# A change to a kernel

A Trainium2 kernel in raw Bass. Each change is traced through the code before it is run; then its result is given, and at the end why.

## The inputs

From the reference program:

~~~python
D_MODEL = 1024
BATCH = 1
SEQ = 512
DEPTH = 1
HEAD_DIM = 128
MIX_WIDTH = D_MODEL
GDN_WIDTH = MIX_WIDTH // 2
RET_WIDTH = MIX_WIDTH - GDN_WIDTH
GDN_HEADS = GDN_WIDTH // HEAD_DIM
RET_HEADS = RET_WIDTH // HEAD_DIM
SHORT_CONV = 4
FFN_CONV = 3
D_FF = ((8 * D_MODEL // 3 + 255) // 256) * 256
CHUNK = 64
RET_ROPE_BASE = 10000.0
EPS = 1e-6
IN_SPLITS = (GDN_WIDTH, GDN_WIDTH, GDN_WIDTH, GDN_WIDTH, GDN_HEADS, GDN_HEADS,
             RET_WIDTH, RET_WIDTH, RET_WIDTH, RET_WIDTH)
IN_COLS = 4 * GDN_WIDTH + 2 * GDN_HEADS + 4 * RET_WIDTH
DEPTH_2 = 2
N_MIXERS = 3
HEAD_DIM_2 = 64
BLOCK = 128
D_FF_2 = 4 * D_MODEL
A_HEADS = D_MODEL // HEAD_DIM_2
A_GROUPS = ((128, 1, 6), (512, 4, 5), (2048, 16, 5))
B_HEADS = D_MODEL // (2 * HEAD_DIM_2)
C_HEADS = D_MODEL // HEAD_DIM_2
C_KV_HEADS = 4
C_GROUP = C_HEADS // C_KV_HEADS
GRID_W = 64
ROPE_THETA = 10000.0
AXIS_ROPE_DIM = HEAD_DIM_2 // 2
NUM_BUCKETS = 32
REL_MAX_DISTANCE = 1024
REL_BIAS_HEADS = A_HEADS
def setup_inputs(seed=0):
    out = dict(first_inputs(seed))
    for name, value in second_inputs(seed + 1).items():
        if name != "x":
            out[name + "_2"] = value
    return out
def setup_inputs(seed=0):
    import zlib
    import numpy as np
    out = dict(_drawn_inputs(seed))
    spreads = {}
    factors = {'gdn_norm_w': 5.841,
     'mlp_norm_w': 3.957,
     'norm_mix_g_2': 4.802,
     'norm_final_g_2': 8.258,
     'b_lambda_2': 5.019,
     'b_subln_g_2': 45.772,
     'norm_mlp_g_2': 3.367}
    for name, (base, spread) in spreads.items():
        noise = np.random.default_rng([zlib.crc32(name.encode()), seed]).standard_normal(out[name].shape)
        drawn = base * np.exp(spread * noise) if base else spread * noise
        out[name] = __import__('jax').numpy.asarray(drawn.astype(out[name].dtype))
    for name, factor in factors.items():
        out[name] = (out[name] * factor).astype(out[name].dtype)
    return out
~~~

## The kernel

This version passes the check below. Parts that the changes do not touch are left out, as marked.

~~~python
import math
from contextlib import ExitStack
import numpy as np
import concourse.bass as bass
from concourse import mybir
F32 = mybir.dt.float32
F32R = mybir.dt.float32r
ALU = mybir.AluOpType
ACT = mybir.ActivationFunctionType
AX_X = mybir.AxisListType.X
P = 128
SEQ = 512
D = 1024
KD = D // P
# ... lines 15 to 35 left out
    half = BUCKETS // 2
# ... lines 37 to 58 left out
    first = np.cumsum([0] + [n for _, n in GROUPS])
# ... lines 60 to 81 left out
        at, n = CONST_AT[name]
# ... lines 83 to 126 left out
PARTS_IN = ((0, 1), (1, 2), (2, 3), (3, 4), (4, 6), (6, 8))
# ... lines 128 to 149 left out
        self.kt, self.upg, self.cols, self.step, self.iters = kt, upg, cols, step, iters
# ... lines 151 to 155 left out
def build(nc, t, out):
# ... lines 157 to 165 left out
    with ctx:
# ... lines 167 to 174 left out
        (scratch_r,) = region(("scratch_r", [P, KD, SEQ], F32R))
        scratch = sb("scratch", [P, KD, SEQ])
# ... lines 177 to 196 left out
        n_hi, n_lo, ff_hi, ff_lo = region(("n_hi", [P, KD, SEQ], F32R), ("n_lo", [P, KD, SEQ], F32R),
# ... lines 198 to 228 left out
        (n_whole,) = region(("whole_behind", [P, 3 * KD, SEQ], F32), ("n_whole", [P, KD, SEQ], F32))[1:]
# ... lines 230 to 251 left out
        N_HI, N_LO, FF_HI, FF_LO = (tiles_of(v) for v in (n_hi, n_lo, ff_hi, ff_lo))
# ... lines 253 to 267 left out
        t_tiles = consts[:, late:late + 8 * SEQ].rearrange("p (k n) -> p k n", n=SEQ)
        EARLY, LATER = slice(0, SEQ // 2), slice(SEQ // 2, SEQ)
        def operand(v, spare, name):
# ... lines 271 to 311 left out
        norm_sq, norm_six, norm_two, norm_r, norm_hi, norm_lo = (
            sem(n) for n in ("norm_sq", "norm_six", "norm_two", "norm_r", "norm_hi", "norm_lo"))
# ... lines 314 to 318 left out
        def at(name):
            if name not in stages:
                stages[name] = sem(name)
            return stages[name]
# ... lines 323 to 336 left out
        p_qkvs, p_o, p_in, p_dn = [], [], [], []
        for layer, (qkv, wo) in enumerate((("a_w_qkv_2", "a_w_o_2"), ("b_w_qkv_2", "b_w_o_2"))):
# ... lines 339 to 348 left out
        for ph in residual_from.values():
            ph.norm = True
        p_qkv = p_qkvs[1]
        A_PAIRS = [(tile, (2 * half, 2 * half + 1)) for tile in range(3) for half in range(2)]
# ... lines 353 to 479 left out
        for n, key in enumerate(ring):
# ... lines 481 to 513 left out
        a_own, d_own = [act_own, 0, 0, 0], [dve_own, 0, 0, 0]
# ... lines 515 to 518 left out
        def own_act(act, ins):
            own(act, ins, a_own)
# ... lines 521 to 531 left out
        NORM = {n: i for i, n in enumerate((0, 1, 2, 4, 5, 6, 7))}
        ADDED = {n: i for i, n in enumerate((0, 1, 4, 5, 6, 7))}
        SPLIT = {0: 0, 1: 1, 2: 2, 4: 3, 5: 4, 6: 5}
        SUMMED = {n: i for i, n in enumerate((0, 1, 2, 3, 4, 5, 6))}
# ... lines 536 to 541 left out
        def sum_low(dve, n, square_sum):
            hi, lo = sum_parts(n)
            dve.wait_ge(at("sum_hi"), SUMMED[n] + 1)
            done(dve, dve.tensor_tensor(lo, square_sum, hi.bitcast(F32), ALU.subtract), at("sum_lo"), SUMMED[n] + 1)
        def residual_part(eng, n, part):
            group_left(eng, residual_from[n], part + 1)
        def done(eng, ins, what, value):
            ins.then_inc(what, 1)
            eng.wait_ge(what, value)
        SMALL = {n: g_small[:, i, :] for i, n in enumerate(
# ... lines 552 to 562 left out
        def chunk_of(tiles, c):
            return tiles[:, :, c * P:(c + 1) * P]
# ... lines 565 to 576 left out
            done(eng, eng.tensor_tensor(proj[:, 16 + h, :], proj[:, 28 + h, :], length_roots("rr", h), ALU.mult), at("rr_scaled"), h + 1)
        def odd_blocks(v, n):
            return v.rearrange("p h (q two b) -> p h q two b", two=2, b=1 << n)[:, :, :, 1, :]
        def quad(b):
            return b[:, :].rearrange("p (h d) -> p h d", h=4)
# ... lines 582 to 627 stand in the diff
                eng.wait_ge(w_used, v - (1 if op[0] == "A" else 0))
            elif u == DOWN:
                if op == "S14":
                    piece_used(eng, m, ("A12", DOWN))
                else:
                    eng.wait_ge(w_used, v - (0 if op == "A22" else 1))
            elif op != "A22":
                piece_used(eng, m, (PIECE_OF_OP[op][-1], u - 1))
        def place(name, u):
            return DOWN_PLACE[name] if u == DOWN else PLACE[name] + (u % 2 if name == "A22" else 0)
        def places(v, op, u):
            n = place(PIECE_OF_OP[op][0], u)
            return v[:, n * SEQ:(n + len(PIECE_OF_OP[op])) * SEQ]
        def raw_piece(m, op, u):
            v = raw[:, unit_index(m, u) % 2, :].rearrange("p (k two n) -> p two k n", two=2, n=GC)
            return {"A1": v[:, :, :, 0:P], "A12": v[:, 1, :, 0:P], "A22": v[:, 1, :, P:GC], "A11": v[:, 0, :, 0:P]}[op]
        def by_rows(v, op=None):
            return v.rearrange("p (two k n) -> p two k n", two=2, n=P) if op == "A1" else v.rearrange("p (k n) -> p k n", n=P)
        def sum_piece(op, u):
            first, n = {"S23": (0, 2), "S14": (2, 2), "S2": (0, 1), "S3": (1, 1), "S1": (2, 1), "S4": (3, 1)}[op]
            return s_parts[u % 2 if u < UNITS else 0][:, first * SEQ:(first + n) * SEQ]
        def source(m, op, u):
            return by_rows(sum_piece(op, u)) if op[0] == "S" else raw_piece(m, op, u)
        def first_row(u):
            return kept_rows[:, u % 2, :]
# ... lines 653 to 659 stand in the diff
            return bank[0:4] if u in (0, 2) else bank[4:8]
        block = ctx.enter_context(nc.Block())
        def weight_loads(sp, ph):
            def round_(it, first):
                for j in range(1 if first else 0, ph.per):
                    g, q = divmod(j, ph.upg)
# ... lines 666 to 677 left out
            begin = 0
            if ph.u0 == 0:
                round_(0, True)
                begin = 1
            if ph.iters - begin == 1:
                round_(begin, False)
            elif ph.iters > begin:
                with sp.Fori(begin, ph.iters) as it:
                    round_(it, False)
        def input_part(eng, i):
            tiles = slice(*PARTS_IN[i])
            eng.dma_start(hT[:, tiles, :], t["x_tiles"][:, tiles, :]).then_inc(x_loaded[i], 16)
# ... lines 690 to 742 left out
        table = t["bias_table"]
        def shifts(row, at0, n):
            return bass.AP(tensor=table.tensor, offset=row * RB_COLS + at0, ap=[[1, P], [1, n]])
# ... lines 746 to 752 left out
        def plain_squares(pool):
            for part, f in enumerate((2, 4, 6)):
                pool.wait_ge(norm_sq, 3 * NORM[2] + 1 + part)
# ... lines 756 to 816 left out
        def project(pe, ph, hi, lo, tiles_ready=None, norm=None, pairs_ready=None, order=range(KD), between=None, begun=0, halved=None, behind_first=None):
# ... lines 818 to 893 left out
            begin = begun
            if tiles_ready:
                round_(0, True)
                begin = 1
# ... lines 898 to 904 left out
        def norm_sums(pe, n):
            b = ring_group(pe, ("norm", n))
            pe.wait_ge(at("sum_lo"), SUMMED[n] + 1)
            hi, lo = sum_parts(n)
# ... lines 909 to 1015 left out
        def head_lengths(pe, name, n):
            hi, lo = length_parts(name, n)
# ... lines 1018 to 1138 left out
        def output(pe, ph, unit, k, hi, lo, ready):
# ... lines 1140 to 1143 left out
            for tile in range(2):
                ins = products(proj_bank[2 * unit + tile], unit, tile, k, hi[k], lo[k], k == 0, k == KD - 1)
                if k == KD - 1:
                    ins.then_inc(w_used if tile else tile0_ready, 1)
        def mlp_tensor(pe, layer, s):
            for quarter in range(4):
                m = 4 * layer + quarter
                if quarter:
                    burst_tensor(pe, m)
                else:
                    project(pe, p_in[m], N_HI, N_LO, (norm_lo, KD * s), (4, 6)[layer])
                if has_down(m):
                    begun_down_tensor(pe, m)
                    block_tensor(pe, m, DOWN)
                    plain_down(pe, m, 3)
                else:
                    project(pe, p_dn[m], FF_HI, FF_LO, pairs_ready=(ff_lo_ready, FF_BEFORE + 4 * m, 2))
        def begun_down_tensor(pe, m):
            ph = p_dn[m]
# ... lines 1163 to 1172 left out
        def plain_down(pe, m, n):
            ph = p_dn[m]
# ... lines 1175 to 1180 left out
        def piece_product(pe, m, piece, b):
            name, u = piece
            n = place(name, u)
            if u < UNITS:
                hi, lo = (operand(v, spare, FACTORS[name]) for v, spare in ((n_hi, ff_hi), (n_lo, ff_lo)))
            else:
                hi, lo = down_operand(FACTORS[name])
                if FACTORS[name][0] == "T":
                    piece_split(pe, m, FACTORS[name], DOWN, "lo")
            for k in range(KD // 2):
                cols = slice(n * SEQ + k * P, n * SEQ + (k + 1) * P)
                nc.tensor.matmul(b, w_hi_flat[:, cols], hi[:, k, :], start=k == 0, stop=False)
                before = nc.tensor.matmul(b, w_hi_flat[:, cols], lo[:, k, :], start=False, stop=False)
                ins = nc.tensor.matmul(b, w_lo_flat[:, cols], hi[:, k, :], start=False, stop=k == KD // 2 - 1)
            ins.then_inc(at("piece_used"), 1)
# ... lines 1196 to 1199 left out
        def block_tensor(pe, m, u):
            x, y, z, w = unit_banks(u)
            g = unit_group(m, u)
            pe.wait_ge(bank_free, g if u == DOWN else g + 1)
            piece_split(pe, m, "A1", u, "lo")
            piece_product(pe, m, ("A11", u), x[:, EARLY])
            piece_product(pe, m, ("A12", u), y[:, EARLY])
            if u == 0:
                pe.wait_ge(bank_free, g + 2)
            piece_split(pe, m, "A22", u, "lo")
            piece_product(pe, m, ("A22", u), z[:, EARLY])
            piece_split(pe, m, "S23", u, "lo")
            piece_product(pe, m, ("S2", u), y[:, LATER])
            piece_product(pe, m, ("S3", u), w[:, EARLY])
            piece_split(pe, m, "S14", u, "lo")
            piece_product(pe, m, ("S1", u), z[:, LATER])
            kept(pe, m, u)
# ... lines 1217 to 1223 stand in the diff
            if group == 0:
                s = 384 - NEAR_CHUNKS[part]
                return v[:, s:s + P]
            return v[:, (3 - part) * P:(4 - part) * P]
# ... lines 1228 to 1231 left out
        def a_parts(n):
            tile, tiles = A_PAIRS[n]
            if tile < 3:
                return [(i, c) for i in tiles for c in NEAR_OF_TILE[i]]
            return [(i, i) for i in tiles]
        def layer_a_tensor(pe):
            ph = p_qkvs[0]
            for step in range(A_STEPS):
# ... lines 1240 to 1243 left out
                if u == 0:
                    k, tile = divmod(step, 2)
# ... lines 1246 to 1277 left out
        def attention_a_parts(pe, step):
            if step in A_SCORES:
# ... lines 1280 to 1287 left out
                for k, (i, c) in enumerate(a_parts(n)):
                    for e, (group, _) in enumerate(a_heads(n)):
# ... lines 1290 to 1315 left out
        def values_staged(pe, r, part):
            if part == 0:
# ... lines 1318 to 1322 left out
        def weighted_values(pe, n):
            tile, tiles = A_PAIRS[n]
# ... lines 1325 to 1342 left out
        def value_products(u, c, k):
            b, wide = proj_bank[c // 2][:, c % 2 * GC:(c % 2 + 1) * GC], slice(k * GC, (k + 1) * GC)
            hi, lo = (n[k][:, c * P:(c + 1) * P] for n in (N_HI, N_LO))
# ... lines 1346 to 1408 left out
        def output_b(pe, unit, k):
# ... lines 1410 to 1415 left out
            for tile in range(2):
# ... lines 1417 to 1419 left out
                elif (unit, k, tile) == (0, 3, 1):
                    ins.then_inc(at("output_begun"), 1)
# ... lines 1422 to 1529 left out
        def split_hi(act, v0, s, it=0, per=0):
# ... lines 1531 to 1536 left out
        def split_lo(dve, v0, s, it=0, per=0):
            cols = unit_cols(v0, per)
            dve.wait_ge(hi_ready, it * per + v0 + 1)
            dve.tensor_tensor(w_lo[:, s, cols], raw[:, s, cols], w_hi[:, s, cols].bitcast(F32), ALU.subtract).then_inc(lo_ready, 1)
# ... lines 1541 to 1549 left out
        def first_split_lo(dve, i):
            dve.wait_ge(hi_ready if i == LAST_IN else at("first_hi"), 1 if i == LAST_IN else i + 1)
            ins = dve.tensor_tensor(w_lo[:, 0, FIRST[i]], raw[:, 0, FIRST[i]], w_hi[:, 0, FIRST[i]].bitcast(F32), ALU.subtract)
# ... lines 1553 to 1565 left out
        def second_split_lo(dve, i):
            dve.wait_ge(hi_ready if i == LAST_SECOND else at("second_hi"), 2 if i == LAST_SECOND else i + 1)
            cols = SECOND_PART[i]
            ins = dve.tensor_tensor(w_lo[:, 1, cols], raw[:, 1, cols], w_hi[:, 1, cols].bitcast(F32), ALU.subtract)
# ... lines 1570 to 1573 left out
        def output_begun_hi(act):
            ph = p_o[1]
            act.wait_ge(w_loaded[0], 16 * (ph.u0 // 2 + 2))
            act.wait_ge(at("output_begun"), 1)
            done(act, act.activation(w_hi[:, 0, SECOND[0]], raw[:, 0, SECOND[0]], ACT.Copy), at("piece_hi"), PIECE_HI_ENDS)
        def output_begun_lo(dve):
            dve.wait_ge(at("piece_hi"), PIECE_HI_ENDS)
            a = SECOND[0]
            done(dve, dve.tensor_tensor(w_lo[:, 0, a], raw[:, 0, a], w_hi[:, 0, a].bitcast(F32), ALU.subtract), at("piece_lo"), PIECE_HI_ENDS)
        def output_split_hi(act, v0, s, it=0, per=0):
            if v0 != p_o[1].u0 + 2:
                split_hi(act, v0, s, it, per)
# ... lines 1586 to 1588 left out
        def output_split_lo(dve, v0, s, it=0, per=0):
# ... lines 1590 to 1594 left out
            done(dve, dve.tensor_tensor(w_lo[:, 0, b], raw[:, 0, b], w_hi[:, 0, b].bitcast(F32), ALU.subtract), lo_ready, v0 + 1)
        def rounds(eng, ph, mine, own_per, split, group, early=None, between=None, leave=False, begun=False):
            def round_(it, ahead, begun=False):
                for g in range(2):
                    for q in range(ph.upg):
                        j = g * ph.upg + q
                        if early and q == ph.upg - 1:
                            early(it, g)
                        if (ahead or j + 2 < ph.per) and not (leave and j == ph.per - 1) and not (begun and j == 0):
                            split(eng, ph.u0 + 2 + j, j % 2, it, ph.per)
                    group(it, g)
                    if between and g == 0:
                        between()
            loop = ph.iters - 1 if ph.norm else ph.iters
            if loop == 1:
                round_(0, True)
            elif loop:
                first = 1 if begun else 0
                if begun:
                    round_(0, True, True)
                with eng.Fori(first, loop) as it:
                    begin = mine[1]
                    mine[1], mine[2], mine[3] = begin - first * own_per, it, own_per
                    round_(it, True)
                    assert mine[1] - begin == own_per - first * own_per
                    mine[1], mine[2], mine[3] = begin + (loop - first) * own_per, 0, 0
# ... lines 1621 to 1623 left out
            else:
                eng.wait_ge(w_used, it * ph.per + ph.u0 + (g + 1) * ph.upg)
            return proj_bank[2 * g + tile]
        def free_group(eng, ins, ph, it, g):
# ... lines 1628 to 1664 stand in the diff
            if op[0] == "S":
                summed(act, m, u, {"S23": 2, "S14": 3}[op])
            else:
                unit_loaded(act, unit_index(m, u))
            places_free(act, m, op, u)
            ins = act.activation(by_rows(places(w_hi_flat, op, u), op), source(m, op, u), ACT.Copy)
            ins.then_inc(hi_ready if op == "A22" else at("piece_hi"), 1)
            piece_split(act, m, op, u, "hi")
        def piece_low(dve, m, op, u):
            piece_split(dve, m, op, u, "hi")
            ins = dve.tensor_tensor(by_rows(places(w_lo_flat, op, u), op), source(m, op, u), by_rows(places(w_hi_flat, op, u), op).bitcast(F32), ALU.subtract)
            ins.then_inc(lo_ready if op == "A22" else at("piece_lo"), 1)
            piece_split(dve, m, op, u, "lo")
        def begun_high(act, m):
            v = p_dn[m].u0
            piece_used(act, m, ("A22", UNITS - 1))
            unit_loaded(act, v)
            done(act, act.activation(w_hi[:, 0, :], raw[:, 0, :], ACT.Copy), hi_ready, v + 1)
        def paired_sums(dve, m, u):
            unit_loaded(dve, unit_index(m, u))
            if u == 1 and m % 4 > 1:
                piece_used(dve, m - 1, ("S3", DOWN))
            v, s = raw[:, unit_index(m, u) % 2, :], s_parts[u % 2 if u < UNITS else 0]
# ... lines 1688 to 1700 stand in the diff
            return v.unsqueeze(1).broadcast_to([P, 2, SEQ // 2])
        def first_taken(dve, m, u):
            kept(dve, m, u)
            piece_used(dve, m, ("S2", u))
            own_dve(dve, dve.tensor_tensor(halves(unit_rows(u)[:, 0, :]), halves(unit_banks(u)[1][:, :]), twice(first_row(u)), ALU.add))
        def third_taken(dve, m, u):
            piece_used(dve, m, ("S3", u))
            own_dve(dve, dve.tensor_tensor(third_row(u), unit_banks(u)[3][:, EARLY], unit_rows(u)[:, 0, LATER], ALU.add))
        def second_taken(dve, m, u):
            piece_used(dve, m, ("S1", u))
            z, row = unit_banks(u)[2], unit_rows(u)[:, 0, LATER]
            own_dve(dve, dve.tensor_tensor(row, z[:, LATER], row, ALU.add))
            own_dve(dve, dve.tensor_tensor(halves(unit_rows(u)[:, 1, :]), halves(z[:, :]), twice(third_row(u)), ALU.add))
        def last_taken(dve, m, u):
            piece_used(dve, m, ("S4", u))
            row = unit_rows(u)[:, 0, LATER]
# ... lines 1717 to 1723 stand in the diff
            row, y = down_rows()[0], unit_banks(u)[1]
            kept(dve, m, u)
            piece_used(dve, m, ("S2", u))
            own_dve(dve, dve.tensor_tensor(third_row(u), y[:, LATER], first_row(u), ALU.add))
            own_dve(dve, dve.tensor_tensor(row, y[:, :], row, ALU.add))
            own_dve(dve, dve.tensor_tensor(halves(row), halves(row), twice(first_row(u)), ALU.add))
        def third_added(dve, m, u):
            piece_used(dve, m, ("S3", u))
            own_dve(dve, dve.tensor_tensor(third_row(u), unit_banks(u)[3][:, EARLY], third_row(u), ALU.add))
        def second_added(dve, m, u):
            piece_used(dve, m, ("S1", u))
            row, below = down_rows()
            z = unit_banks(u)[2]
            own_dve(dve, dve.tensor_tensor(row[:, LATER], z[:, LATER], row[:, LATER], ALU.add))
            own_dve(dve, dve.tensor_tensor(below, z[:, :], below, ALU.add))
            own_dve(dve, dve.tensor_tensor(halves(below), halves(below), twice(third_row(u)), ALU.add))
        def last_added(dve, m, u):
# ... lines 1741 to 1755 stand in the diff
                piece_split(act, m, "S14", UNITS - 1, "lo")
            ins = act.activation(t_high(name), t_whole(scratch, name), ACT.Copy)
            ins.then_inc(at("piece_hi"), 1)
            piece_split(act, m, name, DOWN, "hi")
        def t_split_low(dve, m, name):
            piece_split(dve, m, name, DOWN, "hi")
            ins = dve.tensor_tensor(t_whole(scratch_r, name), t_whole(scratch, name), t_high(name).bitcast(F32), ALU.subtract)
            ins.then_inc(at("piece_lo"), 1)
            piece_split(dve, m, name, DOWN, "lo")
# ... lines 1765 to 1769 left out
        def unit_high(act, m, u):
            done(act, act.activation(ff_hi[:, 2 * u:2 * u + 2, :], unit_rows(u), ACT.Copy), ff_hi_ready, FF_BEFORE - 1 + 4 * m + u + 1)
        def unit_low(dve, m, u):
            dve.wait_ge(ff_hi_ready, FF_BEFORE - 1 + 4 * m + u + 1)
            done(dve, dve.tensor_tensor(ff_lo[:, 2 * u:2 * u + 2, :], unit_rows(u), ff_hi[:, 2 * u:2 * u + 2, :].bitcast(F32), ALU.subtract),
                 ff_lo_ready, FF_BEFORE + 4 * m + u + 1)
        def own_splits(eng, ph, split, between=None):
            for j in range(ph.per - 2):
                split(eng, ph.u0 + (ph.iters - 1) * ph.per + 2 + j, j % 2)
                if between and j == 0:
                    between()
        def next_split(eng, n, split, j):
            ph = residual_from[n]
            split(eng, ph.u0 + ph.iters * ph.per + j, j)
# ... lines 1784 to 1788 left out
        def squared(act, n, part):
            a, b = PARTS[part]
            done(act, act.activation(scratch[:, a:b, :], hT[:, a:b, :], ACT.Square), norm_sq, 3 * NORM[n] + part + 1)
        def norm_scalar(act, n):
# ... lines 1793 to 1798 stand in the diff
                             norm_hi, KD * SPLIT[n] + f + 1)
                squared(act, n, part)
            if n == 0:
                first_inputs_scalar(act)
            else:
                input_part(0)
                own_splits(act, ph, split_hi)
                next_split(act, n, split_hi, 0)
                input_part(1)
                input_part(2)
            if n == 0:
                act.wait_ge(consts_loaded, 16)
                own_act(act, act.activation(ones_r[:, :], ones, ACT.Copy))
                split_hi(act, p_conv.u0 + 2, 0)
            else:
                act.preload_act_table_set("natural_log_exp_and_others")
            if n == 2:
                next_split(act, n, split_hi, 1)
# ... lines 1817 to 1820 left out
                split_hi(act, p_qkvs[0].u0 + 2, 0)
# ... lines 1822 to 1831 left out
            if n:
                next_split(act, n, split_hi, 1)
# ... lines 1834 to 1838 left out
        def first_inputs_scalar(act):
            def high(f):
                act.wait_ge(x_loaded[PART_OF[f]], 16)
                done(act, act.activation(n_hi[:, f, :], hT[:, f, :], ACT.Copy, scale=input_weight(0, f)), norm_hi, f + 1)
            for i, (f, end) in enumerate(PARTS_IN):
# ... lines 1844 to 1853 left out
            for part in range(3):
                squared(act, 0, part)
        def first_inputs_vector(dve):
            def low(f):
                dve.wait_ge(x_loaded[PART_OF[f]], 16)
                dve.wait_ge(norm_hi, f + 1)
                done(dve, dve.scalar_tensor_tensor(n_lo[:, f, :], hT[:, f, :], input_weight(0, f), n_hi[:, f, :].bitcast(F32),
                                                   ALU.mult, ALU.subtract), norm_lo, f + 1)
            for i, (f, end) in enumerate(PARTS_IN):
# ... lines 1863 to 1868 left out
            for i in range(BESIDE, len(SECOND_IN)):
                second_split_lo(dve, i)
        def last_norm_scalar(act):
            ph = residual_from[7]
# ... lines 1873 to 1878 stand in the diff
                    act.wait_ge(at("h_six"), 1)
                else:
                    own_act(act, act.activation(act_mark[:, :], eps, ACT.Sqrt))
                    group_left(act, ph, 3)
# ... lines 1883 to 1885 left out
        def last_norm_vector(dve):
            ph = residual_from[7]
            def weighted(a, b):
                for f in range(a, b):
                    done(dve, dve.tensor_scalar(h_w[:, f, :], hT[:, f, :], par_col("norm_final", f), None, ALU.mult),
# ... lines 1891 to 1897 stand in the diff
                ins = dve.tensor_tensor(hT[:, f, :], hT[:, f, :], b[:, :], ALU.add)
                if f == 6:
                    done(dve, ins, at("h_six"), 1)
                else:
                    free_group(dve, ins, ph, ph.iters - 1, 1)
# ... lines 1903 to 1911 left out
        def input_low(dve, n, a, b):
            for f in range(a, b) if n in SPLIT else ():
                dve.wait_ge(norm_hi, KD * SPLIT[n] + f + 1)
                done(dve, dve.scalar_tensor_tensor(n_lo[:, f, :], hT[:, f, :], input_weight(n, f), n_hi[:, f, :].bitcast(F32),
                                                   ALU.mult, ALU.subtract), norm_lo, KD * SPLIT[n] + f + 1)
        def norm_vector(dve, n):
            ph = residual_from.get(n)
            def low(a, b):
                input_low(dve, n, a, b)
# ... lines 1921 to 1927 stand in the diff
                low(*PARTS[2])
            else:
                first_inputs_vector(dve)
                two = scratch[:, 0:2, :]
# ... lines 1932 to 1950 left out
            if n == 0:
                dve.wait_ge(at("early_hi"), 1)
                done(dve, dve.tensor_tensor(ab_lo, ab_raw[:, :, :], ab_hi.bitcast(F32), ALU.subtract), at("early_lo"), 1)
                split_lo(dve, p_conv.u0 + 2, 0)
                dve.wait_ge(at("early_hi"), 2)
                done(dve, dve.tensor_tensor(rel_lo[:, :], rel_bias[:, :], rel_hi[:, :].bitcast(F32), ALU.subtract), at("early_lo"), 2)
# ... lines 1957 to 1982 left out
        def in_place(dve, tiles):
            dve.wait_ge(at("in_place_root"), 1)
            for f in tiles:
# ... lines 1986 to 2038 left out
        def mixer_scalar(act):
# ... lines 2040 to 2087 left out
            def chunk_high(c):
                act.wait_ge(at("gr_scaled"), c + 1)
                done(act, act.activation(chunk_of(ff_hi[:, 4:8, :], c), four(0, c), ACT.Copy), at("gdn_mix_hi"), c + 1)
# ... lines 2091 to 2123 left out
        def no_group(it, g):
# ... lines 2125 to 2127 left out
        def ffn_scalar(act, half):
            ph = p_up[half]
            r0 = (0, half_a // 2)[half]
            def group(it, g):
# ... lines 2132 to 2141 left out
                if g == 1:
                    act.wait_ge(at("convolved"), it * 2 + 2 * r0 + 7)
                    done(act, act.activation(scratch[:, 0:2, :], scratch[:, 0:2, :], ACT.Silu), ff_g, it + r0 + 1)
                    for tile in range(2):
                        act.wait_ge(ff_t, it * 2 + 2 * r0 + tile + 1)
                        done(act, act.activation(ff_hi[:, bass.ds(it * 2 + tile, 1), :], scratch[:, tile:tile + 1, :], ACT.Copy),
                             ff_hi_ready, it * 2 + 2 * r0 + tile + 1)
            rounds(act, ph, a_own, 0, split_hi, group)
        def mlp_scalar(act, layer):
            first = 4 * layer
            def group(it, g):
# ... lines 2153 to 2155 left out
                done(act, act.activation(ff_hi[:, bass.ds(it * 4 + 2 * g, 2), :], scratch[:, 2 * g:2 * g + 2, :], ACT.Copy),
                     ff_hi_ready, it * 2 + FF_BEFORE - 1 + 4 * first + g + 1)
            rounds(act, p_in[first], a_own, 2, split_hi, group)
            ph = p_dn[first]
            operands_high(act, first)
            split_hi(act, ph.u0 + 2, 0)
            operands_high_late(act, first)
            split_hi(act, ph.u0 + 3, 1)
            for op in PIECE_OF_OP:
                piece_high(act, first + 1, op, 0)
            for m in range(first + 1, first + 4):
# ... lines 2167 to 2173 stand in the diff
            t_split_high(act, m, "T2")
            piece_high(act, m, "A1", DOWN)
            piece_high(act, m, "S23", DOWN)
            t_split_high(act, m, "T3")
            piece_high(act, m, "A22", DOWN)
            first_kept(act, m, DOWN)
# ... lines 2180 to 2187 stand in the diff
                if u + 1 == UNITS:
                    begun_high(act, m)
                else:
                    piece_high(act, m, "A1", u + 1)
# ... lines 2192 to 2195 left out
                if u + 1 < UNITS:
                    for op in ("A22", "S23", "S14"):
                        piece_high(act, m, op, u + 1)
            rectified_unit(act, m, UNITS - 1)
            squared_unit(act, m, UNITS - 1)
            unit_high(act, m, UNITS - 1)
            split_hi(act, p_dn[m].u0 + 1, 1)
        def layer_a_scalar(act):
            ph = p_qkvs[0]
            def exps(n):
                act.wait_ge(at("m_neg"), n + 1)
                tiles = A_PAIRS[n][1]
                w = SEQ // len(tiles)
                for e, (group, hh) in enumerate(a_heads(n)):
                    for k, i in enumerate(tiles):
# ... lines 2211 to 2222 left out
            def staged(r, part):
                b = ring_read(act, ("av", r, part))
                chunks = A_CHUNKS[r, part]
# ... lines 2226 to 2232 left out
                ring_done(act, ins, ("av", r, part))
# ... lines 2234 to 2236 left out
            for step in range(A_STEPS):
                u, off = divmod(step, 2 * KD)
# ... lines 2239 to 2254 left out
                if step in A_HIGH:
                    split_hi(act, ph.u0 + A_HIGH[step] + 1, (A_HIGH[step] + 1) % 2)
            split_hi(act, ph.u0 + 13, 1)
# ... lines 2258 to 2265 left out
            rounds(act, p_o[0], a_own, 0, split_hi, no_group)
# ... lines 2267 to 2547 left out
        def square_rest(dve, name, n, square):
            hi, lo = length_parts(name, n)
# ... lines 2550 to 2634 left out
        def copies(dve, ph, tile0, between=None, leave=False, after=None, behind_first=None):
# ... lines 2636 to 2647 left out
            rounds(dve, ph, d_own, 2, split_lo, no_group, group, between, leave)
        def residual_group(dve, ph, it, g):
            for tile in range(2):
                b = group_tile(dve, ph, it, g, tile)
                h = hT[:, bass.ds(it * 4 + 2 * g + tile, 1), :]
                ins = dve.tensor_tensor(h, h, b[:, :].unsqueeze(1), ALU.add)
                if tile == 0:
                    own_dve(dve, ins)
            free_group(dve, ins, ph, it, g)
        def residual(dve, ph, split=split_lo):
            rounds(dve, ph, d_own, 2, split, no_group, lambda it, g: residual_group(dve, ph, it, g))
        def mlp_vector(dve, layer):
            first = 4 * layer
# ... lines 2661 to 2668 left out
            def square_low(it, g):
                n = it * 2 + FF_BEFORE + 4 * first + g
                dve.wait_ge(ff_hi_ready, n)
                done(dve, dve.tensor_tensor(ff_lo[:, 4 * it + 2 * g:4 * it + 2 * g + 2, :], scratch[:, 2 * g:2 * g + 2, :],
                                            ff_hi[:, 4 * it + 2 * g:4 * it + 2 * g + 2, :].bitcast(F32), ALU.subtract),
                     ff_lo_ready, n + 1)
            for it in range(2):
# ... lines 2676 to 2679 left out
                if it == 0:
                    normed(dve, first, layer)
            operand_sums(dve, first)
            ph = p_dn[first]
# ... lines 2684 to 2686 left out
            residual_group(dve, ph, 0, 0)
# ... lines 2688 to 2690 left out
            residual_group(dve, ph, 0, 1)
# ... lines 2692 to 2694 left out
            residual_group(dve, ph, 1, 0)
            piece_low(dve, first + 1, "A1", 0)
            piece_low(dve, first + 1, "A22", 0)
            paired_sums(dve, first + 1, 1)
            residual_group(dve, ph, 1, 1)
            piece_low(dve, first + 1, "S23", 0)
            piece_low(dve, first + 1, "S14", 0)
            for m in range(first + 1, first + 4):
# ... lines 2703 to 2709 stand in the diff
            t_split_low(dve, m, "T4")
            t_split_low(dve, m, "T2")
            piece_low(dve, m, "A1", DOWN)
            piece_low(dve, m, "S23", DOWN)
            t_split_low(dve, m, "T3")
            piece_low(dve, m, "A22", DOWN)
            residual_group(dve, ph, 0, 0)
            residual_group(dve, ph, 0, 1)
# ... lines 2718 to 2723 stand in the diff
            second_added(dve, m, DOWN)
            second_sum(dve, m + 1, 0)
            fourth_sum(dve, m + 1, 0)
            last_added(dve, m, DOWN)
            piece_low(dve, m + 1, "A1", 0)
            piece_low(dve, m + 1, "A22", 0)
            paired_sums(dve, m + 1, 1)
            residual_group(dve, ph, 1, 1)
            piece_low(dve, m + 1, "S23", 0)
            piece_low(dve, m + 1, "S14", 0)
        def burst_vector(dve, m):
            for u in range(UNITS):
                more = u + 1 < UNITS
                if more:
# ... lines 2738 to 2741 left out
                    piece_low(dve, m, "A1", u + 1)
# ... lines 2743 to 2745 left out
                else:
                    split_lo(dve, p_dn[m].u0, 0)
# ... lines 2748 to 2750 left out
                if more:
                    piece_low(dve, m, "S23", u + 1)
                second_taken(dve, m, u)
                if more:
                    piece_low(dve, m, "S14", u + 1)
                last_taken(dve, m, u)
            if has_down(m):
                paired_sums(dve, m, DOWN)
                second_sum(dve, m, DOWN)
                fourth_sum(dve, m, DOWN)
            unit_low(dve, m, UNITS - 1)
            split_lo(dve, p_dn[m].u0 + 1, 1)
        def layer_a_vector(dve):
            ph = p_qkvs[0]
            def taken_tile(u, tile):
# ... lines 2766 to 2773 left out
                to = a_stage[:, tile, :] if kind == 2 else (a_q, a_k)[kind][:, 2 * r + tile, :]
                turn = [[-1, SEQ]] if kind else [[1, SEQ]]
                if 2 * r + tile >= 3:
                    to = to.rearrange("p (b a) -> p a b", b=4)
# ... lines 2778 to 2780 left out
                if kind:
                    ins = dve.tensor_tensor(to, src, roots, ALU.mult)
                else:
                    ins = dve.scalar_tensor_tensor(to, src, HD ** -0.5, roots, ALU.mult, ALU.mult)
# ... lines 2785 to 2791 left out
            def scores(n):
                tile, tiles = A_PAIRS[n]
                nt = len(tiles)
# ... lines 2795 to 2802 left out
                for e, (group, hh) in enumerate(a_heads(n)):
                    b = ring_read(dve, ("s", n, e))
                    for k, i in enumerate(tiles):
# ... lines 2806 to 2812 left out
                for group, hh, e, count in by_group(n):
                    m = stat_m[:, group, tiles[0]:tiles[0] + nt, hh:hh + count].rearrange("p t h -> p h t")
                    ins = dve.tensor_scalar(neg_m[:, n % 6, e:e + count, 0:nt], m, -1.0, None, ALU.mult)
                done(dve, ins, at("m_neg"), n + 1)
            def shares(n):
                tiles = A_PAIRS[n][1]
# ... lines 2819 to 2916 left out
        def layer_b_vector(dve):
            ph = p_qkv
            sums, neg_lam, sub = b_small[:, 40:42], b_small[:, 42:43], b_small[:, 43:44]
            def taken_tile(u, tile):
# ... lines 2921 to 2928 left out
                to = b_tile(kind, 2 * r + tile)
# ... lines 2930 to 3112 left out
def kernel(**inputs):
# ... lines 3114 to 3125 left out
    tensors["bias_table"] = nc.dram_tensor("bias_table", (HEADS, RB_COLS), _mybir.dt.float32, kind="Internal").ap()
# ... lines 3127 to 3131 left out
~~~

## The check

Each version is built for the chip and then run in the instruction-level simulator with its race detector on. The run must end, and the outputs must be finite and agree with the reference within bounds. A version can fail by a data race, a semaphore race, a deadlock, NaN or inf, wrong values, a read of memory that it has not written, or a refusal by the build. The simulator fills memory that was never written with NaN and refuses most reads of bytes that still belong to an earlier tile.

## Change 1, to the kernel above

~~~diff
--- before.py
+++ after.py
@@ -582,46 +582,50 @@
         UNITS, FF_BEFORE = 4, 1 + half_a + half_b
         FACTORS = {"A11": "B11", "A12": "B21", "A22": "T4", "S2": "T2", "S3": "T3", "S1": "T1", "S4": "B22"}
         BLOCKS, DOWN = UNITS + 1, UNITS
-        PIECES = [(name, u) for u in range(BLOCKS) for name in FACTORS]
-        PIECE_AT = {piece: n for n, piece in enumerate(PIECES)}
         PLACE = {"A11": 0, "A12": 1, "A22": 2, "S2": 4, "S3": 5, "S1": 6, "S4": 7}
         DOWN_PLACE = {"A11": 0, "A12": 1, "A22": 4, "S2": 2, "S3": 3, "S1": 0, "S4": 1}
         PIECE_OF_OP = {"A1": ("A11", "A12"), "A22": ("A22",), "S23": ("S2", "S3"), "S14": ("S1", "S4")}
-        SPLITS = [(op, u) for u in range(UNITS) for op in ("A1", "S23", "S14")]
-        SPLITS += [(op, DOWN) for op in ("T4", "T2", "A1", "S23", "T3", "S14", "T1")]
-        SPLIT_AT = {op: n for n, op in enumerate(SPLITS)}
         T_SUMS = ("T1", "T3", "T2", "T4")
-        SUM_AT = [3 * u for u in range(BLOCKS)]
-        OPERANDS, SUMS = 4, KD + 4
+        OPERANDS = 4
+        DOWN_SPLITS = ("T4", "T2", "A1", "S23", "T3", "S14", "T1")
         def has_down(m):
-            return m % 4 in (1, 2)
-        def counted(m, each, short, begin):
-            layer, quarter = divmod(m, 4)
-            return layer * (begin + 2 * each + short) + (begin + (quarter - 1) * each if quarter else 0)
+            return m % 4 > 0
         def unit_index(m, u):
             return p_in[m].u0 + u if u < UNITS else p_dn[m].u0 + 2
         def unit_group(m, u):
             return p_in[m].g0 + u if u < UNITS else p_dn[m].g0 + 2
-        def pieces_before(m):
-            return counted(m, len(PIECES), len(FACTORS) * UNITS, 0)
-        def splits_before(m):
-            return counted(m, len(SPLITS), 3 * UNITS, OPERANDS) + m // 4
-        def sums_before(m):
-            return counted(m, 3 * BLOCKS + len(T_SUMS), 3 * UNITS, SUMS)
-        def kept_before(m):
-            return counted(m, BLOCKS, UNITS, 0)
-        PIECE_HI_ENDS = OPERANDS + 2 * len(SPLITS) + 3 * UNITS + 1
-        def split_count(m, op):
-            return splits_before(m) + SPLIT_AT[op] + 1
+        piece_count, split_count, sum_count, kept_count = {}, {}, {}, {}
+        def count(table, *key):
+            table[key] = len(table) + 1
+        for layer in range(2):
+            for n in range(KD + 4):
+                count(sum_count, 4 * layer, "operand", n)
+            if layer:
+                count(split_count, 4, "output_begun")
+            for n in range(OPERANDS):
+                count(split_count, 4 * layer, "operand", n)
+            for m in range(4 * layer + 1, 4 * layer + 4):
+                for u in range(BLOCKS if has_down(m) else UNITS):
+                    count(kept_count, m, u)
+                    for name in FACTORS:
+                        count(piece_count, m, name, u)
+                    for op in DOWN_SPLITS if u == DOWN else ("A1", "S23", "S14"):
+                        count(split_count, m, op, u)
+                    for n in (1, 2, 3):
+                        count(sum_count, m, u, n)
+                if has_down(m):
+                    for name in T_SUMS:
+                        count(sum_count, m, name)
+        PIECE_HI_ENDS = split_count[4, "output_begun"]
         def piece_split(eng, m, op, u, what):
             if op == "A22":
                 eng.wait_ge({"hi": hi_ready, "lo": lo_ready}[what], unit_index(m, u) + 1)
             else:
-                eng.wait_ge(at("piece_" + what), split_count(m, (op, u)))
+                eng.wait_ge(at("piece_" + what), split_count[m, op, u])
         def piece_used(eng, m, piece):
-            eng.wait_ge(at("piece_used"), pieces_before(m) + PIECE_AT[piece] + 1)
+            eng.wait_ge(at("piece_used"), piece_count[(m,) + piece])
         def summed(eng, m, u, n):
-            eng.wait_ge(at("sums_ready"), sums_before(m) + SUM_AT[u] + n)
+            eng.wait_ge(at("sums_ready"), sum_count[m, u, n])
         def places_free(eng, m, op, u):
             v = unit_index(m, u)
             if u == 0:
@@ -653,7 +657,7 @@
         def third_row(u):
             return kept_rows[:, 2 + u % 2, :]
         def kept(eng, m, u):
-            eng.wait_ge(at("kept"), kept_before(m) + u + 1)
+            eng.wait_ge(at("kept"), kept_count[m, u])
         def unit_rows(u):
             return scratch[:, 2 * u:2 * u + 2, :]
         def unit_banks(u):
@@ -1217,7 +1221,7 @@
             piece_product(pe, m, ("S4", u), x[:, LATER])
         def burst_tensor(pe, m):
             if m % 4 == 1:
-                pe.wait_ge(at("piece_lo"), splits_before(m))
+                pe.wait_ge(at("piece_lo"), split_count[m - 1, "operand", OPERANDS - 1])
             for u in range(UNITS):
                 block_tensor(pe, m, u)
         def keys(v, group, part):
@@ -1628,37 +1632,34 @@
             done(eng, ins, bank_free, it * 2 + ph.g0 + g + 3)
         def operands_high(act, m):
             act.wait_ge(w_used, p_in[m].u0 + 4)
-            act.wait_ge(at("sums_ready"), sums_before(m) + KD)
-            n0 = splits_before(m + 1) - OPERANDS
+            act.wait_ge(at("sums_ready"), sum_count[m, "operand", KD - 1])
             for half in range(2):
                 tiles = slice(4 * half, 4 * half + 4)
-                done(act, act.activation(n_hi[:, tiles, :], n_whole[:, tiles, :], ACT.Copy), at("piece_hi"), n0 + half + 1)
+                done(act, act.activation(n_hi[:, tiles, :], n_whole[:, tiles, :], ACT.Copy), at("piece_hi"), split_count[m, "operand", half])
         def operands_high_late(act, m):
-            n0 = splits_before(m + 1) - OPERANDS
-            act.wait_ge(at("sums_ready"), sums_before(m) + SUMS)
-            act.wait_ge(at("piece_lo"), n0 + 2)
+            act.wait_ge(at("sums_ready"), sum_count[m, "operand", KD + 3])
+            act.wait_ge(at("piece_lo"), split_count[m, "operand", 1])
             for half in range(2):
                 tiles = slice(KD + 4 * half, KD + 4 * half + 4)
-                done(act, act.activation(ff_hi[:, tiles, :], t_tiles[:, 4 * half:4 * half + 4, :], ACT.Copy), at("piece_hi"), n0 + half + 3)
+                done(act, act.activation(ff_hi[:, tiles, :], t_tiles[:, 4 * half:4 * half + 4, :], ACT.Copy), at("piece_hi"), split_count[m, "operand", 2 + half])
         def normed(dve, m, layer):
             for f in range(KD):
                 done(dve, dve.scalar_tensor_tensor(n_whole[:, f, :], hT[:, f, :], input_weight((4, 6)[layer], f), rstd[:, :], ALU.mult, ALU.mult),
-                     at("sums_ready"), sums_before(m) + f + 1)
+                     at("sums_ready"), sum_count[m, "operand", f])
         def operand_sums(dve, m):
             near, far = near_far(n_whole)
-            n0 = sums_before(m) + KD
+            n0 = sum_count[m, "operand", KD] - 1
             done(dve, dve.tensor_tensor(t_parts[:, 0], near[:, :, LATER], near[:, :, EARLY], ALU.subtract), at("sums_ready"), n0 + 1)
             done(dve, dve.scalar_tensor_tensor(t_parts[:, 1], far[:, :, LATER], -1.0, t_parts[:, 0], ALU.mult, ALU.subtract), at("sums_ready"), n0 + 2)
             done(dve, dve.scalar_tensor_tensor(t_parts[:, 2], far[:, :, LATER], -1.0, near[:, :, LATER], ALU.mult, ALU.subtract), at("sums_ready"), n0 + 3)
             done(dve, dve.tensor_tensor(t_parts[:, 3], t_parts[:, 1], far[:, :, EARLY], ALU.add), at("sums_ready"), n0 + 4)
         def operand_low(dve, m, n):
-            n0 = splits_before(m + 1) - OPERANDS
-            dve.wait_ge(at("piece_hi"), n0 + n + 1)
+            dve.wait_ge(at("piece_hi"), split_count[m, "operand", n])
             half = slice(4 * (n % 2), 4 * (n % 2) + 4)
             spare = slice(KD + 4 * (n % 2), KD + 4 * (n % 2) + 4)
             whole, hi, lo = ((n_whole[:, half, :], n_hi[:, half, :], n_lo[:, half, :]) if n < 2 else
                              (t_tiles[:, half, :], ff_hi[:, spare, :], ff_lo[:, spare, :]))
-            done(dve, dve.tensor_tensor(lo, whole, hi.bitcast(F32), ALU.subtract), at("piece_lo"), n0 + n + 1)
+            done(dve, dve.tensor_tensor(lo, whole, hi.bitcast(F32), ALU.subtract), at("piece_lo"), split_count[m, "operand", n])
         def unit_loaded(eng, v):
             eng.wait_ge(w_loaded[v % 2], 16 * (v // 2 + 1))
         def piece_high(act, m, op, u):
@@ -1688,13 +1689,13 @@
             a = bass.AP(tensor=v.tensor, offset=v.offset, ap=[v.ap[0], [P, 2], [2 * GC, KD // 2], [1, P]])
             b = bass.AP(tensor=v.tensor, offset=v.offset + P, ap=[v.ap[0], [GC, 2], [2 * GC, KD // 2], [1, P]])
             to = s[:, SEQ:3 * SEQ].rearrange("p (q k n) -> p q k n", q=2, n=P)
-            done(dve, dve.tensor_tensor(to, a, b, ALU.subtract), at("sums_ready"), sums_before(m) + SUM_AT[u] + 1)
+            done(dve, dve.tensor_tensor(to, a, b, ALU.subtract), at("sums_ready"), sum_count[m, u, 1])
         def second_sum(dve, m, u):
             done(dve, dve.tensor_tensor(by_rows(sum_piece("S2", u)), by_rows(sum_piece("S1", u)), raw_piece(m, "A11", u), ALU.subtract),
-                 at("sums_ready"), sums_before(m) + SUM_AT[u] + 2)
+                 at("sums_ready"), sum_count[m, u, 2])
         def fourth_sum(dve, m, u):
             done(dve, dve.tensor_tensor(by_rows(sum_piece("S4", u)), raw_piece(m, "A12", u), by_rows(sum_piece("S2", u)), ALU.add),
-                 at("sums_ready"), sums_before(m) + SUM_AT[u] + 3)
+                 at("sums_ready"), sum_count[m, u, 3])
         def halves(v):
             return v.rearrange("p (a n) -> p a n", a=2)
         def twice(v):
@@ -1717,7 +1718,7 @@
             done(dve, dve.tensor_tensor(row, unit_banks(u)[0][:, LATER], row, ALU.add), bank_free, unit_group(m, u) + 3)
         def first_kept(act, m, u):
             piece_used(act, m, ("A11", u))
-            done(act, act.activation(first_row(u), unit_banks(u)[0][:, EARLY], ACT.Copy), at("kept"), kept_before(m) + u + 1)
+            done(act, act.activation(first_row(u), unit_banks(u)[0][:, EARLY], ACT.Copy), at("kept"), kept_count[m, u])
         def down_rows():
             return hT[:, 4, :], hT[:, 5, :]
         def first_added(dve, m, u):
@@ -1741,15 +1742,20 @@
             piece_used(dve, m, ("S4", u))
             row = down_rows()[0][:, LATER]
             done(dve, dve.tensor_tensor(row, unit_banks(u)[0][:, LATER], row, ALU.add), bank_free, unit_group(m, u) + 3)
+        def third_unit_added(dve, m):
+            first_added(dve, m, DOWN)
+            third_added(dve, m, DOWN)
+            second_added(dve, m, DOWN)
+            last_added(dve, m, DOWN)
         def down_sums(dve, m):
-            n0 = sums_before(m) + 3 * BLOCKS
+            n0 = sum_count[m, T_SUMS[0]] - 1
             t1, t3, t2, t4 = (t_whole(scratch, name) for name in T_SUMS)
             done(dve, dve.tensor_tensor(t1, t3, t1, ALU.subtract), at("sums_ready"), n0 + 1)
             done(dve, dve.scalar_tensor_tensor(t3, t2, -1.0, t3, ALU.mult, ALU.subtract), at("sums_ready"), n0 + 2)
             done(dve, dve.scalar_tensor_tensor(t2, t2, -1.0, t1, ALU.mult, ALU.subtract), at("sums_ready"), n0 + 3)
             done(dve, dve.tensor_tensor(t4, t2, t4, ALU.add), at("sums_ready"), n0 + 4)
         def t_split_high(act, m, name):
-            act.wait_ge(at("sums_ready"), sums_before(m) + 3 * BLOCKS + len(T_SUMS))
+            act.wait_ge(at("sums_ready"), sum_count[m, T_SUMS[-1]])
             if name == "T1":
                 piece_used(act, m, ("A22", DOWN))
             else:
@@ -1793,6 +1799,8 @@
             ph = residual_from.get(n)
             def input_part(part):
                 residual_part(act, n, part)
+                if n == 5 and part == 0:
+                    piece_split(act, 3, "T1", DOWN, "lo")
                 if n in SPLIT:
                     for f in range(*PARTS[part]):
                         done(act, act.activation(n_hi[:, f, :], hT[:, f, :], ACT.Copy, scale=input_weight(n, f)),
@@ -1873,6 +1881,8 @@
             own_splits(act, ph, split_hi)
             for part in range(2):
                 residual_part(act, 7, part)
+                if part == 0:
+                    piece_split(act, 7, "T1", DOWN, "lo")
                 squared(act, 7, part)
             for f in (6, 7):
                 if f == 6:
@@ -1891,7 +1901,7 @@
                          h_ready, KD + f + 1)
             own_splits(dve, ph, split_lo)
             weighted(0, 4)
-            residual_group(dve, ph, ph.iters - 1, 0)
+            third_unit_added(dve, 7)
             weighted(4, 6)
             for f in (6, 7):
                 b = group_tile(dve, ph, ph.iters - 1, 1, f - 6)
@@ -1921,7 +1931,10 @@
             if n:
                 low(*PARTS[0])
                 own_splits(dve, ph, split_lo, (lambda: weighted_squares(dve, 0, 4)) if n == 2 else None)
-                residual_group(dve, ph, ph.iters - 1, 0)
+                if n == 5:
+                    third_unit_added(dve, 3)
+                else:
+                    residual_group(dve, ph, ph.iters - 1, 0)
                 low(*PARTS[1])
                 next_split(dve, n, split_lo, 0)
                 residual_group(dve, ph, ph.iters - 1, 1)
@@ -2167,7 +2180,6 @@
                 burst_scalar(act, m)
                 if has_down(m):
                     down_scalar(act, m)
-            rounds(act, p_dn[first + 3], a_own, 0, split_hi, no_group)
         def down_scalar(act, m):
             ph = p_dn[m]
             t_split_high(act, m, "T4")
@@ -2180,8 +2192,9 @@
             piece_high(act, m, "S14", DOWN)
             t_split_high(act, m, "T1")
             split_hi(act, ph.u0 + 3, 1)
-            for op in PIECE_OF_OP:
-                piece_high(act, m + 1, op, 0)
+            if m % 4 < 3:
+                for op in PIECE_OF_OP:
+                    piece_high(act, m + 1, op, 0)
         def burst_scalar(act, m):
             for u in range(UNITS):
                 first_kept(act, m, u)
@@ -2703,7 +2716,6 @@
                 burst_vector(dve, m)
                 if has_down(m):
                     down_vector(dve, m)
-            residual(dve, p_dn[first + 3])
         def down_vector(dve, m):
             ph = p_dn[m]
             down_sums(dve, m)
@@ -2718,6 +2730,8 @@
             piece_low(dve, m, "S14", DOWN)
             t_split_low(dve, m, "T1")
             split_lo(dve, ph.u0 + 3, 1)
+            if m % 4 == 3:
+                return
             first_added(dve, m, DOWN)
             third_added(dve, m, DOWN)
             paired_sums(dve, m + 1, 0)
~~~

### Trace

1. Inventory, in diff order.
 - Counting helpers become dictionaries (`piece_count`, `split_count`, `sum_count`, `kept_count`), and `has_down(m)` becomes `m % 4 > 0`. Semaphores: piece_hi, piece_lo, piece_used, sums_ready, kept.
 - `kept`, `burst_tensor`, the operand functions, the sum functions and `first_kept` take their values from the dictionaries.
 - `third_unit_added` is new: it touches hT tiles 4 and 5, kept_rows and banks 4..7.
 - Act gains `piece_split(act, 3 or 7, "T1", DOWN, "lo")` before squaring part 0.
 - `norm_vector` (n == 5) and `last_norm_vector` call `third_unit_added` in place of `residual_group(..., 0)`.
 - The closing `rounds(act, p_dn[first+3], ...)` and `residual(dve, ...)` go away.
 - `down_scalar` skips the m+1 pieces when m % 4 == 3, and `down_vector` returns early there.

2. Do the new split counts match the order of increments? Layer 0: operands give 1..4. m=1 gives 4 units x 3 = 12, then DOWN's 7, so 5..23. m=2 ends at 42 and m=3 at 61. "output_begun" is 62 and the layer 1 operands are 63..66. Act in `down_scalar` issues T4, T2, A1, S23, T3, A22, S14, T1, with A22 on hi_ready; `DOWN_SPLITS` lists that same order. Vector repeats it for lo. The old constant was 4 + 38 + 12 + 1 = 55; seven more splits give 62. `burst_tensor` at m=1 waits for 4, as before. The counts agree.

3. Sums: layer 0 operands are 1..12, m=1 units 13..24, DOWN 25..27, T sums 28..31. `burst_vector` does `paired_sums`, `second_sum` and `fourth_sum` for DOWN before `down_sums`, and `n0 = sum_count[m, T_SUMS[0]] - 1` is 27, so the T sums reach 28..31. `operand_sums` has n0 = 9 - 1 = 8, giving 9..12. Layer 1 begins after m=3's 19, consistent with m=3 now incrementing those. Pieces: 7 per unit in the order A11, A12, A22, S2, S3, S1, S4, which is the order in `block_tensor`. Kept is 5 per quarter with DOWN. Closed.

4. Does the PE stream agree for m=3? `mlp_tensor` tests the same `has_down`, so PE runs `begun_down_tensor`, `block_tensor(pe, 3, DOWN)`, `plain_down(pe, 3, 3)`. Weight units are u0 and u0+1 (split in the burst), u0+2 as DOWN pieces and u0+3 via `split_hi(act, ph.u0 + 3, 1)` and `split_lo`. The burst's u0 and u0+1 splits do not depend on `has_down`. The removed `rounds` had iters - 1 = 1 trip, splitting u0+2 and u0+3 once; both are replaced. With two units per trip, `own_splits` has range(per - 2) empty and `next_split` begins at u0+4. No unit is split twice or missed.

5. Residual groups: the old loop did (0,0) and (0,1), and the norm did (1,0) and (1,1). `down_vector` now does (0,0) and (0,1), then returns; the norm does `third_unit_added` and (1,1). `last_added` frees at `unit_group + 3` = g0+5, and `free_group` for (1,0) gives 2 + g0 + 0 + 3 = g0+5. Rows are `hT[:, 4, :]` and `hT[:, 5, :]`, which are it*4 + 0 and 1. Act's part 1 read of tiles 4 and 5 waits for that group, and every earlier write in the block is waited on through `own_dve`.

6. Does Act's part 0 wait deadlock? Act has issued T1 high and `split_hi(u0+3)` before the norm. Vector's T1 low needs only T1 high and sits before `split_lo(u0+3)`. Vector's first norm step, `low(0..3)`, waits for norm_hi, which Act signals after T1 low. `third_unit_added` then needs kept (issued in `down_scalar`), S2, S3, S1 and S4 from PE. PE needs only work already issued. No cycle appears.

7. Scratch hazard: `squared` for part 0 writes `scratch[:, a:b, :]`, and the T sums live in scratch and are read by `t_split_low`. T1 is the last low split, with S14 and T3 earlier on the same Vector queue and each counted at completion. The new T1 low wait orders the Act write for both n=5 and n=7. Part 1 is behind part 0 on Act. Act's own T high reads are covered too, since T1 low follows T1 high.

8. Weight places: A22 of DOWN sits at place 4, inside slot 1. `split_hi(u0+3, 1)` overwrites it; `t_split_high` T1 comes first on Act and waits `piece_used(act, m, ("A22", DOWN))`, so PE is done there. Slot 0 is next overwritten by u0+4, whose split waits on w_used like the plain splits. The m=1 and m=2 streams lean on the same count, but what follows differs here: unit u0+4 is a whole split instead of pieces. The body of `split_hi` is left out.

9. PSUM: DOWN is unit 4, so `unit_banks` gives `bank[4:8]`. The norm's ring group may use the same banks. `norm_sums` waits for sum_lo, built from squares of all tiles, tiles 4 and 5 included; those follow `last_added`, so Vector's reads end before PE writes. The next project waits on the bank_free sequence, whose values are unchanged. The Trainium skill warns that any two engines on one bank and quadrant collide; here semaphores separate them.

10. Operands PE still reads during the norm: T low in scratch_r, T high (its view is left out) and ff_hi/ff_lo. At n=5 Act writes n_hi[0:4] and Vector n_lo[0:4]; `piece_product` for DOWN takes `down_operand`, and bursts need n_hi and n_lo intact across quarters, so T cannot live there. For n=7, `weighted(0, 4)` writes h_w before PE has necessarily finished S1 with T1. The old code already ran it beside PE's reads of ff, so h_w is not ff; whether it shares bytes with scratch_r or the T high area is decided in left-out lines. No printed line shows an overlap.

11. Early return in `down_vector` skips `paired_sums(m+1)` and the m+1 pieces; `down_scalar` skips the same ones, so no waiter remains. Python own counts need no loop adjustment. The Winograd form on one more block per layer keeps the hi/lo split products, so added rounding should be small.

12. Forecast: counts, group frees and splits all balance. The riskiest new access is Act's squaring into scratch beside Vector's T splits, closed by `piece_split(act, 3, "T1", DOWN, "lo")` and its m=7 twin. What remains is the unseen placement of h_w. A pass is expected.

Verdict before the run: it passes the check (chance of passing: 76 in 100).

### Result

The version failed with a data race.

~~~text
RaceCondition: Single-core race (core 0)
WRITE(scratch) without proper synchronization with prior op READ(scratch_r) which is PE instruction #6320, but this WRITE is only synchronized with PE instructions through #6306.
Prior Instruction I-7040 :  PE Matmult out=[dt.float32@bank7_set:[[512, 128], [1, 256]]] in=[dt.float32r@scratch_r_set+256:[[4096, 128], [1, 256]], dt.float32r@w_hi_set+1536:[[4096, 128], [1, 128]]] start_tensor_calc=False stop_tensor_calc=False tile_size=(128, 128) tile_position=(0, 0) 
Current Instruction I-12837 : ACT Activation wait:S[norm_hi]>=36 out=[dt.float32@scratch_set:[[4096, 128], [1, 2048]]] in=[dt.float32@hT_set:[[4096, 128], [1, 2048]], 0, 1, 0] func=ActivationFunctionType.Square  update:S[norm_sq]++1
~~~

## Trying a fix

The current instruction is Act's Square of part 0 at n = 5: norm_hi 36 is KD * SPLIT[5] + 3 + 1, and it writes 2048 elements of scratch. The prior read is PE's second product of S3 at DOWN, the low T3 at scratch_r+256 against place 3 (w_hi+1536) into bank7. The newest PE work that Act has waited for is A22 at DOWN, in `t_split_high` of T1. Taking #6306 as its last product, twelve of S2 and two of S3 give #6320. The added `piece_split(act, 3, "T1", DOWN, "lo")` orders the write after Vector wrote the low parts, not after PE read them. Act needs PE's count for S1, the last piece with a T factor; a wait for S3 would leave T1 exposed. The twin for quarter 7 has the same slip.

~~~diff
--- before.py
+++ after.py
@@ -1801,5 +1801,5 @@
                 residual_part(act, n, part)
                 if n == 5 and part == 0:
-                    piece_split(act, 3, "T1", DOWN, "lo")
+                    piece_used(act, 3, ("S1", DOWN))
                 if n in SPLIT:
                     for f in range(*PARTS[part]):
@@ -1883,5 +1883,5 @@
                 residual_part(act, 7, part)
                 if part == 0:
-                    piece_split(act, 7, "T1", DOWN, "lo")
+                    piece_used(act, 7, ("S1", DOWN))
                 squared(act, 7, part)
             for f in (6, 7):
~~~

S1 waits for T1's low split and follows A22, S2 and S3 on PE, so its count covers Vector's writes and every PE read of T. No semaphore value changes. S1 needs only work issued before either norm, so no waiting cycle is visible. The remaining risk is a second race that this one hid, chiefly `weighted(0, 4)` writing h_w, whose placement is left out, beside PE's last pieces. A pass is likely. Chance of passing: 84 in 100.

The patched version passed the check.

The pass confirms that waiting for S1 orders Act's Square behind PE's reads in the simulator; the patched version was not run on a chip. It cures the fault. At n == 5 the wait stands ahead of part 0's `n_hi` writes, so these give up their overlap with S2, S3 and S1. That a wait for S3 "would leave T1 exposed" rests on T1's place, which is left out. The quarter 7 hunk was not tested alone.

## Why change 1 failed

The rule is that a low split's count makes an operand ready and says nothing of its having been read. `piece_product` itself waits for T1's low split before S1's matmuls, so a wait for that split alone leaves the reads open. Before the change `has_down(3)` was false: quarter 3 ended in a plain down projection on `FF_HI, FF_LO`, with no T operand in `scratch_r`. The results on a chip could be wrong too: the Trainium skill's page "Trainium Architecture — The Big Picture" calls unsynchronised concurrent access to one memory a real hazard, and a lagging PE would multiply squares of hT.

The trace in hindsight. Step 7 went wrong: "The new T1 low wait orders the Act write". It ordered the write behind Vector's and Act's own reads and never asked about PE. Step 10 named "T low in scratch_r" among operands PE still reads, then looked at the writes to `n_hi`, `n_lo` and h_w and never set Act's Square against it.

The printed code gave the warning. `t_split_low` writes `t_whole(scratch_r, name)` from `t_whole(scratch, name)`, which should have raised the question of shared bytes. Step 8 even quoted Act's wait for A22, while S2, S3 and S1 come later in `block_tensor`.

Step 12 repeated the error by calling the access closed. It also named the placement of h_w as what remained; the patched version leaves `weighted(0, 4)` where it was and passed. The counts in steps 2 and 3 hold, and A22's wait does protect the weight place as step 8 said.

To carry over. When a change makes a block's operands live in a buffer that the next phase overwrites, check that the overwrite is ordered after the last consumer's completion, by that consumer's count or by a later one that implies it. The count that says the operand was produced does not give that order.
